# A change to a kernel

A Trainium2 kernel in raw Bass. Each change is traced through the code before it is run; then its result is given, and at the end why.

## The inputs

From the reference program:

~~~python
D_MODEL = 1024
BATCH = 1
SEQ = 512
DEPTH = 1
DEC_BATCH = 8
DEC_SEQ = 4
PAST_LEN = 4096
PAGE_SIZE = 128
ML_HEADS = 4
ML_DK = 128
ML_DV = 128
GLA_HEADS = 4
GLA_DK = 64
GLA_DV = 128
GLA_RANK = 16
GLA_TAU = 16.0
MIX_WIDTH = ML_HEADS * ML_DV + GLA_HEADS * GLA_DV
CHUNK = 64
N_MEM = 256
XA_HEADS = 4
XA_DH = D_MODEL // XA_HEADS
D_FF = 2816
EPS = 1e-6
IN_SIZES = (ML_HEADS * ML_DK, ML_HEADS * ML_DK, ML_HEADS * ML_DV, ML_HEADS, ML_HEADS, ML_HEADS * ML_DV,
            GLA_HEADS * GLA_DK, GLA_HEADS * GLA_DK, GLA_HEADS * GLA_DV, GLA_RANK, GLA_HEADS * GLA_DV)
D_IN = sum(IN_SIZES)
kernel_name = 'hymba_mlstm_gla_macaron_memxattn_step'
~~~

The reference program's inputs, by name, type and shape:

~~~text
x_prompt: float32 [1, 512, 1024]
x_sample: float32 [8, 4, 1024]
mem_prompt: float32 [1, 256, 1024]
cache_mem_k: float32 [1, 8, 256, 4, 256]
cache_mem_v: float32 [1, 8, 256, 4, 256]
state_mlstm_c: float32 [1, 8, 4, 128, 128]
state_mlstm_n: float32 [1, 8, 4, 128]
state_mlstm_m: float32 [1, 8, 4]
state_gla_s: float32 [1, 8, 4, 64, 128]
ffn1_norm_g: float32 [1, 1024]
ffn1_w_gate: float32 [1, 1024, 2816]
ffn1_w_up: float32 [1, 1024, 2816]
ffn1_w_down: float32 [1, 2816, 1024]
mix_norm_g: float32 [1, 1024]
w_in: float32 [1, 1024, 3608]
mlstm_b_i: float32 [1, 4]
mlstm_b_f: float32 [1, 4]
mlstm_out_g: float32 [1, 512]
gla_w_a2: float32 [1, 16, 256]
gla_b_a: float32 [1, 256]
gla_out_g: float32 [1, 512]
w_out: float32 [1, 1024, 1024]
xattn_norm_g: float32 [1, 1024]
mem_norm_g: float32 [1, 1024]
xattn_w_q: float32 [1, 1024, 1024]
xattn_w_k: float32 [1, 1024, 1024]
xattn_w_v: float32 [1, 1024, 1024]
xattn_w_o: float32 [1, 1024, 1024]
ffn2_norm_g: float32 [1, 1024]
ffn2_w_gate: float32 [1, 1024, 2816]
ffn2_w_up: float32 [1, 1024, 2816]
ffn2_w_down: float32 [1, 2816, 1024]
final_norm_g: float32 [1024]
~~~

## The kernel

This version passes the check below. Parts that the changes do not touch are left out, as marked.

~~~python
import concourse.bass as bass
from concourse import mybir
from contextlib import ExitStack
D = 1024
ND = D // 128
TP, B, TS = 512, 8, 4
NS = B * TS
T = TP + NS
HT = T // 2
FF = 2816
NF = FF // 128
H, DK, DV, GK = 4, 128, 128, 64
L = 128
NC = TP // L
MEM = 256
EPS = 1e-6
RANK = 16
LEVELS = 6
TAU = 16.0
Z_GA, Z_GATE, Z_GQ, Z_GK, Z_GV, Z_MQ, Z_MK, Z_MV, Z_MO, Z_GG, NZ = 0, 1, 2, 4, 6, 10, 14, 18, 22, 26, 30
COL_MQ, COL_MI, COL_MF, COL_MO, COL_GQ, COL_GA, COL_GG = 0, 1536, 1540, 1544, 2056, 3080, 3096
C_ID, C_ONE, C_LEVEL, C_CAUSAL = 0, 128, 256, 256 + (LEVELS + 1) * 64
C_RESTART = C_CAUSAL + 128
C_SCAUSAL = C_RESTART + T
C_OWN = C_SCAUSAL + NS
N_CONST = C_OWN + B
G_FFN1, G_MIX, G_XA, G_MEM, G_FFN2, G_FIN, G_ML, G_GLA, G_BA, N_GAIN = 0, 8, 16, 24, 32, 40, 48, 52, 56, 58
KV_RING = 5
LOG_EXP = "natural_log_exp_and_others"
UNIT = 1024
F32, F32R = mybir.dt.float32, mybir.dt.float32r
ALU, ACT, AX = mybir.AluOpType, mybir.ActivationFunctionType, mybir.AxisListType
def build(nc, a, o):
    ctx = ExitStack()
    with ctx:
        sems = {}
        def sem(name):
            if name not in sems:
                sems[name] = ctx.enter_context(nc.semaphore(name))
            return sems[name]
        base = (nc.sbuf_base + 63) // 64 * 64
        AT_X = base
        AT_XN = AT_X + ND * T * 4
        AT_H = AT_XN + 2 * ND * T * 4
        AT_W = AT_H + 2 * NF * T * 4
        AT_MISC = AT_W + 8 * UNIT * 4
        END = AT_MISC + 32000
        def at(name, shape, offset, dt=F32):
            size = 4
            for n in shape[1:]:
                size *= n
            assert offset + size <= END, name
            return nc.alloc_sbuf_tensor_at(name, shape, dt, offset=offset), (offset + size + 31) // 32 * 32
# ... lines 54 to 75 left out
        AT_SQ = p
# ... lines 77 to 92 left out
        xs_nat, p = at("xs_nat", [NS, D], p)
        gain_rows, p = at("gain_rows", [N_GAIN, 128], p)
        mem_gain, p = at("mem_gain", [ND, 128], p)
        mem_f, p = at("mem_f", [128, ND, MEM], p)
        mem_hi, p = at("mem_hi", [128, ND, MEM], p, F32R)
        mem_lo, p = at("mem_lo", [128, ND, MEM], p, F32R)
        mem_sq, p = at("mem_sq", [128, D], p)
        kv_out = []
        for n in range(2):
            t_, p = at(f"kv_out{n}", [128, 2, 512], p)
            kv_out.append(t_)
        assert p <= AT_W
        z, p = at("z", [128, NZ, T], AT_H)
        rows, p = at("rows", [H, 8, T], p)
        R_U, R_W, R_B, R_M, R_WI, R_EM, R_WL, R_T = range(8)
        decay, p = at("decay", [128, 2, T], p)
        gla_a, p = at("gla_a", [128, NC, H, L], p)
        assert p <= AT_W
        lv_q, lv_k = [], []
        p = AT_H + NZ * T * 4
        for n in range(2):
            t_, p = at(f"lv_q{n}", [128, 2, T], p)
            lv_q.append(t_)
            t_, p = at(f"lv_k{n}", [128, 2, T], p)
            lv_k.append(t_)
        assert p <= AT_H + NZ * T * 4 + 8 * T * 4
        lv_e, p = at("lv_e", [128, 2, T], AT_SQ)
        lv_acc, p = at("lv_acc", [128, NC, H, 64], p)
        lv_tmp, p = at("lv_tmp", [128, NC, H, 64], p)
        assert p <= AT_SQ + 6 * T * 4
        p = AT_XN
        v_tok, p = at("v_tok", [128, H, DV], p)
        kw_tok, p = at("kw_tok", [128, H, DK], p)
        gk_tok, p = at("gk_tok", [128, 2, 128], p)
        gv_tok, p = at("gv_tok", [128, H, DV], p)
        hinv = [at(f"hinv{n}", [128, 2, TP], p + n * 2 * TP * 4)[0] for n in range(2)]
        ew, p = at("ew", [128, H, L], p)
        pw, p = at("pw", [128, H, L], p)
        q_in, p = at("q_in", [128, H, L], p)
        den, p = at("den", [128, H, L], p)
        ucol, p = at("ucol", [128, 2 * H], p)
        il, p = at("il", [128, H], p)
        ring = []
        for n in range(H - 1):
            t_, p = at(f"ring{n}", [128, B, DV], p)
            ring.append(t_)
        ring.append(at(f"ring{H - 1}", [128, B, DV], AT_H)[0])
        s_ta = hf[1][0:NS, 0:12 * NS].rearrange("p (n r k t) -> p n r k t", n=3, r=2, k=2)
        s_a = hf[1][0:NS, 12 * NS:16 * NS].rearrange("p (h t) -> p h t", h=H)
# ... lines 142 to 191 left out
        ps = ctx.enter_context(nc.psum_tensor("ps", [128, 8, 512], F32))
        gg_sig = [sq[0], sig[0], sq[1], sig[1]]
        S_DECAY = 7
        S_DIFF = [9 + 2 * n for n in range(LEVELS + 1)]
        S_QK = [k + 1 for k in S_DIFF]
        S_SCORES = [9] + [k + 2 for k in S_DIFF]
        S_SUM = S_SCORES[-1] + 1
        S_IN, S_OUT, S_ROWS = S_SUM + 1, S_SUM + 2, S_SUM + 3
# ... lines 200 to 205 left out
        own_rows = const[0:2 * NS, C_OWN:C_OWN + B]
        def level_mask(n):
            return const[:, C_LEVEL + 64 * n:C_LEVEL + 64 * n + 64]
        def pair(buf):
            q = 2 * (buf % 4)
            return ps[:, q:q + 2, 0:HT]
        def k_banks(n):
            q = (0, 2, 5)[n % 3]
            return ps[:, q:q + 2, :].rearrange("p b (k m) -> p (b k) m", k=2)
        def head(j):
            return z[:, Z_MQ + j, :] if j < H else z[:, Z_GV + j - H, :]
        def heads_of(tile, n):
            return tile[:, H * NS * n:H * NS * (n + 1)].rearrange("p (h t) -> p h t", h=H)
        def halves(t2d):
            return t2d.rearrange("p (h t) -> p h t", h=2)
        U_KV, B_KV = 0, 0
# ... lines 222 to 226 left out
        U_IN, B_IN = U_DN1 + 3 * ND, B_N2 + 1
        U_OUT, B_OUT = U_IN + NZ, B_IN + NZ
        B_N3 = B_OUT + ND
        assert B_IN % 4 == 2
        U_XQ, B_XQ = U_OUT + ND, B_N3 + 1
        U_XO, B_XO = U_XQ + ND, B_XQ + ND
# ... lines 233 to 236 left out
        U_END = U_DN2 + 3 * ND
        def by_row(w):
            return w[0].rearrange("(kt p) c -> p kt c", p=128)
# ... lines 240 to 245 left out
        DN_K = [(0, 8), (8, 15), (15, 22)]
# ... lines 247 to 250 left out
        def _(sp):
# ... lines 252 to 254 left out
            sp.dma_start(mem_nat[:, :, :], a["mem_prompt"][0].rearrange("(mb p) c -> p mb c", p=128))\
              .then_inc(sem("mem_in"), 16)
            def load(slot, src, free):
                if free is not None:
                    sp.wait_ge(lo_done, free)
                kts, cols = src.shape[1], src.shape[2]
                dst = raw[slot][:, 0:kts * cols].rearrange("p (k c) -> p k c", k=kts)
                sp.dma_start(dst, src).then_inc(raw_ready[slot], 16)
            for u in range(16):
                w, c, kt = (wk, wv)[u // 8], (u // 4) % 2, 2 * (u % 4)
# ... lines 265 to 268 left out
            def load_up(n, u0):
                with sp.Fori(0, NF // 2) as i:
                    for k in range(4):
                        w = (gate, up)[k % 2][n]
                        load((u0 + k) % 4, w[:, :, bass.ds(i * 256 + 128 * (k // 2), 128)], i * 4 + (u0 + k - 3))
            def load_down(n, u0):
                with sp.Fori(0, 2) as i:
                    for k in range(12):
                        lo, hi = DN_K[k % 3]
                        load((u0 + k) % 4, down[n][:, lo:hi, bass.ds(i * 512 + 128 * (k // 3), 128)],
                             i * 12 + (u0 + k - 3))
            def load_blocks(w, u0, bodies, col, step=512):
                with sp.Fori(0, bodies) as i:
                    for k in range(4):
                        load((u0 + k) % 4, w[:, :, bass.ds(i * step + (col + 128 * k), 128)], i * 4 + (u0 + k - 3))
# ... lines 284 to 301 left out
        def _(pool):
            steps = [0]
            def link(ins):
                steps[0] += 1
                ins.then_inc(sem("pool_chain"), 1)
                pool.wait_ge(sem("pool_chain"), steps[0])
            pool.dma_start(xs_nat[:, :], a["x_sample"].rearrange("b t d -> (b t) d")).then_inc(sem("xs_in"), 16)
            pool.dma_start(const[:, C_LEVEL:], a["consts"][:, C_LEVEL:]).then_inc(sem("small_in"), 16)
            pool.dma_start(sel[:, :, :], a["sel"].rearrange("h (k p) -> h k p", k=H)).then_inc(sem("small_in"), 16)
            pool.dma_start(a2w[:, :], a["gla_w_a2"][0]).then_inc(sem("small_in"), 16)
            pool.dma_start(gate_b[0:H, :], a["mlstm_b_i"].rearrange("a h -> h a")).then_inc(sem("small_in"), 16)
            pool.dma_start(gate_b[32:32 + H, :], a["mlstm_b_f"].rearrange("a h -> h a")).then_inc(sem("small_in"), 16)
            pool.dma_start(m0[:, :], a["state_mlstm_m"][0].rearrange("b h -> h b"),
                           allow_slow_non_contiguous=True).then_inc(sem("small_in"), 16)
            for n in range(4):
                pool.wait_ge(sem("evac"), (1, 2, 4, 5)[n])
                dst = (mem_k_out, mem_v_out)[n // 2][:, :, 512 * (n % 2):512 * (n % 2) + 512]
                pool.dma_start(dst, kv_out[n % 2][:, :, :]).then_inc(sem(f"kv_stored{n % 2}"), 16)
            pool.wait_ge(sem("evac"), B_IN)
            pool.memset(gla_a[64:128, :, :, 0:64], 0.0).then_inc(sem("zeros_set"), 1)
            pool.wait_ge(sem("zeros_set"), 1)
            for n in range(1, LEVELS):
                pool.wait_ge(sem("lv_masked"), n + 1)
                pool.tensor_tensor(lv_acc[:, :, :, :], lv_acc[:, :, :, :], lv_tmp[:, :, :, :], ALU.add)\
                    .then_inc(sem("lv_added"), 1)
            c_in = a["state_mlstm_c"][0].rearrange("b h k v -> h k b v")
            s_in = a["state_gla_s"][0].rearrange("b (p r) k v -> p (r k) b v", r=2)
            c_out = o["mlstm_c_s"][0].rearrange("b h k v -> h k b v")
            s_out = o["gla_s_s"][0].rearrange("b (p r) k v -> p (r k) b v", r=2)
            def load_state(n):
                src = c_in[n] if n < H else s_in[n - H]
                pool.dma_start(ring[n % H][:, :, :], src).then_inc(sem(f"state_in{n % H}"), 16)
            pool.wait_ge(sem("pe_unit"), U_IN + NZ)
            pool.memset(s_st[:, :, :], 0.0).then_inc(sem("zeros_set"), 1)
            pool.wait_ge(sem("zeros_set"), 2)
            pool.wait_ge(sem("levels_done"), 1)
            pool.dma_start(s_nrow[:, :], a["state_mlstm_n"][0].rearrange("b h k -> (b h) k"))\
                .then_inc(sem("n_in"), 16)
            pool.wait_ge(sem("rows_made"), 1)
            for n in range(H):
                load_state(n)
            for c in range(NC + 1):
                pool.wait_ge(sem("w_exp"), c + 1)
                if c < NC:
                    pool.tensor_tensor(ew[:, :, :], ew[:, :, :], causal.unsqueeze(1).broadcast_to([128, H, L]),
                                       ALU.mult).then_inc(sem("w_masked"), 1)
                else:
                    pool.tensor_tensor(ew[0:NS, :, 0:NS], ew[0:NS, :, 0:NS],
                                       s_causal.unsqueeze(1).broadcast_to([NS, H, NS]), ALU.mult)\
                        .then_inc(sem("w_masked"), 1)
            pool.wait_ge(sem("kw_done"), NC + 1)
# ... lines 353 to 368 left out
            for n in range(H + 2):
                pool.wait_ge(sem("upd_free"), n + 1)
                dst = c_out[n] if n < H else s_out[n - H]
                pool.dma_start(dst, ring[n % H][:, :, :]).then_inc(sem(f"state_out{n % H}"), 16)
                if n + H < H + 2:
                    pool.wait_ge(sem(f"state_out{n % H}"), 16)
# ... lines 375 to 381 left out
            for n in range(18):
# ... lines 383 to 393 left out
                else:
                    src = (a["cache_mem_k"], a["cache_mem_v"])[n // 10][0, (n - 2) % 8]\
                        .rearrange("(mb p) h d -> p mb (h d)", p=128)
                pool.dma_start(kv[n % KV_RING][:, :, :], src).then_inc(sem(f"kv_in{n % KV_RING}"), 16)
            for c in range(NC):
                pool.wait_ge(sem("y_copied"), c + 1)
# ... lines 400 to 404 left out
        def _(act):
# ... lines 406 to 408 left out
            def link(ins):
                steps[0] += 1
                ins.then_inc(sem("act_chain"), 1)
                act.wait_ge(sem("act_chain"), steps[0])
            def split(u0, i=0, per=0):
                act.wait_ge(raw_ready[u0 % 4], 16 * (u0 // 4 + 1) + i * (4 * per))
                if u0 >= 2:
                    act.wait_ge(pe_unit, i * per + (u0 - 1))
                act.activation(w_hi[u0 % 2][:, :], raw[u0 % 4][:, :], ACT.Copy).then_inc(sem("hi_done"), 1)
            def square(r, src, ready, value, i=0, per=0):
                act.wait_ge(ready, value)
                if r >= 2:
                    act.wait_ge(sem("acc_done"), i * per + (r - 1))
                act.activation(sq[r % 2][:, :], src, ACT.Square).then_inc(sem("sq_done"), 1)
            def norm_inverse(g, buf):
                act.preload_act_table_set(LOG_EXP)
                act.wait_ge(sem("norm_mm"), g + 1)
                act.activation(halves(sig[0][:, :]), pair(buf), ACT.Ln, bias=EPS, scale=1.0 / D).then_inc(evac, 1)
                act.wait_ge(evac, buf + 1)
                act.activation(rinv[:, :], sig[0][:, :], ACT.Exp, scale=-0.5).then_inc(sem("norm_inv"), 1)
            def norm_hi(g, d):
                act.wait_ge(sem("xf_done"), 8 * g + d + 1)
                act.activation(xn_hi[:, d, :], hf[d % 2][:, :], ACT.Copy).then_inc(sem("xnh_done"), 1)
            def norm(g, buf):
                norm_inverse(g, buf)
                for d in range(ND):
                    norm_hi(g, d)
# ... lines 436 to 455 left out
            def kv_evac(n, buf, last_unit):
                act.wait_ge(pe_unit, last_unit + 1)
                if n >= 2:
                    act.wait_ge(sem(f"kv_stored{n % 2}"), 16)
                act.activation(kv_out[n % 2][:, 0, :], ps[:, 2 * (buf % 4), :], ACT.Copy, scale=mem_r[:, 0, 0:1])
                act.activation(kv_out[n % 2][:, 1, :], ps[:, 2 * (buf % 4) + 1, :], ACT.Copy,
                               scale=mem_r[:, 0, 1:2]).then_inc(evac, 1)
# ... lines 463 to 497 left out
                def body(i, splits):
                    for k in range(12):
                        if k % 3 == 2:
                            d = k // 3
                            square(r0 + d, x[:, bass.ds(i * 4 + d, 1), :].rearrange("p a t -> p (a t)"), evac,
                                   i * 4 + (b0 + d + 1), i, 4)
                        if k < splits:
                            split(u0 + k + 2, i, 12)
# ... lines 506 to 516 left out
            def residual(u0, b0, r0):
                with act.Fori(0, 2) as i:
                    for k in range(4):
                        square(r0 + k, x[:, bass.ds(i * 4 + k, 1), :].rearrange("p a t -> p (a t)"), evac,
                               i * 4 + (b0 + k + 1), i, 4)
                        split(u0 + k + 2, i, 4)
# ... lines 523 to 528 left out
            def level_exp(n):
                act.wait_ge(sem("lv_diff"), n)
                link(act.activation(lv_e[:, :, :], lv_e[:, :, :], ACT.Abs))
                act.activation(lv_e[:, :, :], lv_e[:, :, :], ACT.Exp, scale=-1.0 / TAU).then_inc(sem("lv_exp"), 1)
            for k in range(NZ):
                split(U_IN + k + 2)
                if k == S_DECAY:
                    act.wait_ge(sem("y_decay"), 1)
                    link(act.activation(lv_e[:, :, :], decay[:, :, :], ACT.Abs))
                    link(act.activation(lv_e[:, :, :], lv_e[:, :, :], ACT.Exp, scale=-1.0))
                    act.activation(lv_e[:, :, :], lv_e[:, :, :], ACT.Ln, bias=1.0).then_inc(sem("log_decay"), 1)
                if k in S_DIFF:
                    level_exp(S_DIFF.index(k) + 1)
                if k == S_SUM:
                    act.wait_ge(sem("lv_qk"), LEVELS + 1)
                    act.activation(lv_e[:, :, :], decay[:, :, :], ACT.Exp, scale=1.0 / TAU).then_inc(sem("in_exp"), 1)
                if k == S_IN:
                    act.wait_ge(sem("in_diff"), 1)
                    act.activation(lv_e[:, :, :], lv_e[:, :, :], ACT.Exp, scale=1.0 / TAU).then_inc(sem("in_exp"), 1)
                if k == S_IN:
                    act.wait_ge(sem("y_rows"), 1)
# ... lines 550 to 600 left out
            def head_squares(n):
                for j in (2 * n, 2 * n + 1):
                    if n:
                        act.wait_ge(sem("hn_mm"), j - 1)
                    act.activation(sq[j % 2][:, 0:TP], head(j)[:, 0:TP], ACT.Square).then_inc(sem("hn_sq"), 1)
            def head_inverse(n, mms, src, dst):
                act.wait_ge(sem("hn_mm"), mms)
                act.activation(dst, src, ACT.Ln, bias=EPS, scale=1.0 / DV).then_inc(sem("hn_root"), 1)
                act.wait_ge(sem("hn_root"), n + 1)
                act.activation(dst, dst, ACT.Exp, scale=-0.5).then_inc(sem("hn_inv"), 1)
            head_squares(0)
            for n in range(H):
# ... lines 613 to 633 left out
            with act.Fori(0, 2) as i:
                for k in range(4):
                    split(U_XQ + k + 2, i, 4)
            def exp_rows(n_mx, heads, scores, dst):
                for h in range(heads):
                    ins = act.activation(dst(h), scores(h), ACT.Exp, bias=xmx[:, h:h + 1], scale=1.0 / 16,
                                         accum_out=xmx[:, 4 + h:5 + h])
                ins.then_inc(sem("x_exp"), 1)
# ... lines 642 to 644 left out
            def prompt_exp(tb):
                act.wait_ge(sem("x_max"), tb + 1)
                if tb >= 2:
                    act.wait_ge(sem("pT_mm"), tb - 1)
                sc = ps[:, 4 * (tb % 2):4 * (tb % 2) + 2, :].rearrange("p b (k m) -> p (b k) m", k=2)
                exp_rows(tb, H, lambda h: sc[:, h, :], lambda h: prob[tb % 2][:, h, :])
# ... lines 651 to 681 left out
        def _(dve):
            pe_unit, evac = sem("pe_unit"), sem("evac")
            steps = [0]
            def link(ins):
                steps[0] += 1
                ins.then_inc(sem("dve_chain"), 1)
                dve.wait_ge(sem("dve_chain"), steps[0])
            def split(u0, i=0, per=0):
                dve.wait_ge(sem("hi_done"), i * per + (u0 + 1))
                dve.tensor_tensor(w_lo[u0 % 2][:, :], raw[u0 % 4][:, :], w_hi[u0 % 2][:, :].bitcast(F32),
                                  ALU.subtract).then_inc(sem("lo_done"), 1)
            def add_square(r, i=0, per=0):
                dve.wait_ge(sem("sq_done"), i * per + (r + 1))
                if r:
                    dve.wait_ge(sem("acc_done"), i * per + r)
                dve.tensor_tensor(acc[:, :], acc[:, :], sq[r % 2][:, :], ALU.add).then_inc(sem("acc_done"), 1)
            def norm_scale(g, gain, d):
                if d == 0:
                    dve.wait_ge(sem("norm_inv"), g + 1)
                if d == 2:
                    dve.memset(acc[:, :], 0.0)
                if d < ND:
                    if d >= 2:
                        dve.wait_ge(sem("xnl_done"), 8 * g + d - 1)
                    dve.scalar_tensor_tensor(out=hf[d % 2][:, :], in0=x[:, d, :],
                                             scalar=gains[:, gain + d:gain + d + 1], in1=rinv[:, :], op0=ALU.mult,
                                             op1=ALU.mult).then_inc(sem("xf_done"), 1)
                if d >= 1:
                    dve.wait_ge(sem("xnh_done"), 8 * g + d)
                    dve.tensor_tensor(xn_lo[:, d - 1, :], hf[(d - 1) % 2][:, :], xn_hi[:, d - 1, :].bitcast(F32),
                                      ALU.subtract).then_inc(sem("xnl_done"), 1)
            def norm(g, gain):
                for d in range(ND + 1):
                    norm_scale(g, gain, d)
# ... lines 716 to 718 left out
            for d in range(ND):
                dve.wait_ge(sem("memT_mm"), 2 * (d // 2) + 2)
                dve.tensor_scalar(mem_f[:, d, :], ps[:, d // 2, MEM * (d % 2):MEM * (d % 2) + MEM],
                                  gains[:, G_MEM + d:G_MEM + d + 1], None, ALU.mult).then_inc(sem("mem_f_done"), 1)
            for n in range(2):
                dve.wait_ge(sem("mem_hi_done"), n + 1)
# ... lines 725 to 767 left out
            def add_block(d, buf, scale):
                dve.scalar_tensor_tensor(out=halves(x[:, d, :].rearrange("p a t -> p (a t)")), in0=pair(buf),
                                         scalar=scale, in1=halves(x[:, d, :].rearrange("p a t -> p (a t)")),
                                         op0=ALU.mult, op1=ALU.add).then_inc(evac, 1)
            def ffn_down(u0, b0, r0, last):
                def body(i, i0, splits):
                    for k in range(12):
                        if k % 3 == 2:
                            d = k // 3
                            dve.wait_ge(pe_unit, i * 12 + (u0 + 12 * i0 + k + 1))
                            at_d = bass.ds(i * 4 + (4 * i0 + d), 1) if not i0 else slice(4 * i0 + d, 4 * i0 + d + 1)
                            add_block(at_d, b0 + 4 * i0 + d, 0.5)
                            add_square(r0 + 4 * i0 + d, i, 4)
                        if k < splits:
                            split(u0 + 12 * i0 + k + 2, i, 12)
# ... lines 783 to 788 left out
            def residual(u0, b0, r0):
                with dve.Fori(0, 2) as i:
                    for k in range(4):
                        dve.wait_ge(pe_unit, i * 4 + (u0 + k + 1))
                        add_block(bass.ds(i * 4 + k, 1), b0 + k, 1.0)
                        add_square(r0 + k, i, 4)
                        split(u0 + k + 2, i, 4)
# ... lines 796 to 799 left out
            norm(1, G_MIX)
            def row(r, lo=0, hi=T):
                return rows[:, r, lo:hi]
            def by_chunk(r):
                return rows[:, r, 0:TP].rearrange("p (c t) -> p c t", c=NC)
            def by_seq(r):
                return rows[:, r, TP:T].rearrange("p (b t) -> p b t", b=B)
            def make_decay():
                dve.wait_ge(sem("log_decay"), 1)
                link(dve.scalar_tensor_tensor(out=lv_e[:, :, :], in0=decay[:, :, :], scalar=0.0, in1=lv_e[:, :, :],
                                              op0=ALU.min, op1=ALU.subtract))
                for n in range(2):
                    ins = dve.tensor_tensor_scan(decay[:, n, :], restart, lv_e[:, n, :], 0.0, ALU.mult, ALU.add)
                link(ins)
            def level_diff(n):
                half = 1 << (n - 1)
                if n >= 2:
                    dve.wait_ge(sem("lv_qk"), n - 1)
                if half <= 16:
                    dst = lv_e[:, :, :].rearrange("p f t -> p (f t)").rearrange("p (b t) -> p b t", t=2 * half)
                    src = decay[:, :, :].rearrange("p f t -> p (f t)").rearrange("p (b t) -> p b t", t=2 * half)
                    dve.tensor_tensor(dst, src, src[:, :, half - 1:half].broadcast_to(list(src.shape)),
                                      ALU.subtract).then_inc(sem("lv_diff"), 1)
                else:
                    dst = lv_e[:, :, 0:TP].rearrange("p f (b t) -> p f b t", t=2 * half)
                    src = decay[:, :, 0:TP].rearrange("p f (b t) -> p f b t", t=2 * half)
                    dve.tensor_tensor(dst, src, src[:, :, :, half - 1:half].broadcast_to(list(src.shape)),
                                      ALU.subtract).then_inc(sem("lv_diff"), 1)
            def level_qk(n):
                if n >= 3:
                    dve.wait_ge(sem("lv_mm"), n - 1)
                dve.wait_ge(sem("lv_exp"), n)
                if n <= 2:
                    dve.tensor_tensor(s_lv[:, n - 1, 0, :, :], z[:, Z_GQ:Z_GQ + 2, TP:T], lv_e[:, :, TP:T], ALU.mult)
                    dve.tensor_tensor(s_lv[:, n - 1, 1, :, :], z[:, Z_GK:Z_GK + 2, TP:T], lv_e[:, :, TP:T], ALU.mult)
                dve.tensor_tensor(lv_q[n % 2][:, :, 0:TP], z[:, Z_GQ:Z_GQ + 2, 0:TP], lv_e[:, :, 0:TP], ALU.mult)
                dve.tensor_tensor(lv_k[n % 2][:, :, 0:TP], z[:, Z_GK:Z_GK + 2, 0:TP], lv_e[:, :, 0:TP], ALU.mult)\
                   .then_inc(sem("lv_qk"), 1)
            def level_masked(m):
                dve.wait_ge(sem("lv_mm"), m + 1)
                if m >= 2:
                    dve.wait_ge(sem("lv_added"), m - 1)
                for r in range(2):
                    dst = (lv_acc if m == 0 else lv_tmp)[:, :, r::2, :]
                    src = ps[:, 4 + 2 * (m % 2) + r, :].rearrange("p (c k t) -> p c k t", c=NC, k=2)
                    mask = level_mask(m).unsqueeze(1).unsqueeze(1).broadcast_to([128, NC, 2, 64])
                    ins = dve.tensor_tensor(dst, src, mask, ALU.mult)
                ins.then_inc(sem("lv_masked"), 1)
            def level_sum():
                dve.wait_ge(sem("lv_added"), LEVELS - 1)
                dve.wait_ge(sem("lv_masked"), LEVELS + 1)
                dve.wait_ge(sem("zeros_set"), 1)
                for lo in (0, 64):
                    dve.tensor_tensor(gla_a[lo:lo + 64, :, :, lo:lo + 64], lv_acc[lo:lo + 64, :, :, :],
                                      lv_tmp[lo:lo + 64, :, :, :], ALU.add)
                dve.wait_ge(sem("lv_mm"), LEVELS + 2)
                m = LEVELS + 1
                for r in range(2):
                    ins = dve.tensor_scalar(gla_a[0:64, :, r::2, 64:128],
                                            ps[0:64, 4 + 2 * (m % 2) + r, :].rearrange("p (c k t) -> p c k t", c=NC, k=2),
                                            GK ** -0.5, None, ALU.mult)
                link(ins)
                for r in range(2):
                    ins = dve.tensor_tensor(s_ta[:, :, r, :, :],
                                            ps[0:NS, 4 + r, 0:3 * 2 * NS].rearrange("p (n k t) -> p n k t", n=3, k=2),
                                            const[0:NS, C_LEVEL:C_LEVEL + 192].rearrange("p (n t) -> p n t", n=3)
                                            [:, :, 0:NS].unsqueeze(2).broadcast_to([NS, 3, 2, NS]), ALU.mult)
                link(ins)
                s_a_v = s_a[:, :, :].rearrange("p (k r) t -> p r k t", r=2)
                link(dve.tensor_tensor(s_a_v, s_ta[:, 0, :, :, :], s_ta[:, 1, :, :, :], ALU.add))
                link(dve.tensor_tensor(s_a_v, s_a_v, s_ta[:, 2, :, :, :], ALU.add))
            e_last = hf[0][:, 0:2 * (NC + B)].rearrange("p (f n) -> p f n", f=2)
            def into_chunk():
                dve.wait_ge(sem("in_exp"), 1)
                dve.scalar_tensor_tensor(out=z[:, Z_GQ:Z_GQ + 2, :], in0=z[:, Z_GQ:Z_GQ + 2, :],
                                         scalar=GK ** -0.5, in1=lv_e[:, :, :], op0=ALU.mult, op1=ALU.mult)
                dve.tensor_copy(e_last[:, :, 0:NC], lv_e[:, :, L - 1:TP:L])
                link(dve.tensor_copy(e_last[:, :, NC:NC + B], lv_e[:, :, TP + TS - 1:T:TS]))
                for n in range(2):
                    src = decay[:, n, 0:TP].rearrange("p (c t) -> p c t", c=NC)
# ... lines 880 to 885 left out
            def out_of_chunk():
                dve.wait_ge(sem("in_exp"), 2)
                dve.tensor_tensor(z[:, Z_GK:Z_GK + 2, :], z[:, Z_GK:Z_GK + 2, :], lv_e[:, :, :], ALU.mult)\
                   .then_inc(sem("levels_done"), 1)
# ... lines 890 to 904 left out
            def make_weight_rows():
                dve.tensor_tensor(row(R_U), row(R_U), row(R_B), ALU.subtract)
                dve.tensor_tensor(row(R_W), row(R_B), row(R_M), ALU.subtract)
                dve.tensor_copy(by_chunk(R_WI)[:, 1:NC, :],
                                by_chunk(R_M)[:, 0:NC - 1, L - 1:L].broadcast_to([H, NC - 1, L]))
                link(dve.tensor_copy(by_seq(R_WI), m0[:, :].unsqueeze(2).broadcast_to([H, B, TS])))
                dve.tensor_tensor(row(R_WI), row(R_WI), row(R_W), ALU.add)
                dve.tensor_tensor(by_chunk(R_WL), by_chunk(R_U), by_chunk(R_W)[:, :, L - 1:L].broadcast_to([H, NC, L]),
                                  ALU.add)
                dve.tensor_tensor(by_seq(R_WL), by_seq(R_U), by_seq(R_W)[:, :, TS - 1:TS].broadcast_to([H, B, TS]),
                                  ALU.add).then_inc(sem("rows_made"), 1)
            for k in range(NZ):
                dve.wait_ge(pe_unit, U_IN + k + 1)
# ... lines 918 to 945 left out
            def gla_gate(j):
                dve.wait_ge(sem("gg_sig"), j + 1)
                dve.tensor_tensor(z[:, Z_GG + j, :], z[:, Z_GG + j, :], gg_sig[j][:, :], ALU.mult)
# ... lines 949 to 992 left out
                    dve.wait_ge(sem("zeros_set"), 2)
# ... lines 994 to 1023 left out
            def own_values(u):
                if u >= 2:
                    dve.wait_ge(sem("upd_mm"), u - 1)
                if u == H:
                    dve.wait_ge(sem("pair_made"), 1)
                m = NS if u < H else 2 * NS
                src = v_tok[0:NS, u, :] if u < H else gv_pair[:, u - H, :]
                dve.tensor_tensor(v_own[u % 2][0:m, :, :], src.unsqueeze(1).broadcast_to([m, B, DV]),
                                  own_rows[0:m, :].unsqueeze(2).broadcast_to([m, B, DV]), ALU.mult)\
                   .then_inc(sem("v_own"), 1)
            def in_banks(t3d):
                return t3d.rearrange("p b v -> p (b v)").rearrange("p (k f) -> p k f", k=2)
# ... lines 1036 to 1060 left out
            dve.tensor_tensor(s_n2[:, :, :].rearrange("p b h -> p h b"),
                              ps[:, 3, 256:256 + H * B].rearrange("p (h b) -> p h b", h=H),
                              s_n2[:, :, :].rearrange("p b h -> p h b"), ALU.add).then_inc(sem("n2_done"), 1)
            dve.wait_ge(sem("n2_mm"), 1)
            dve.tensor_copy(s_nrow2[:, :], ps[0:NS, 3, 384:384 + DK]).then_inc(sem("n_new"), 1)
            chunk_heads(c, n)
            def gated(j, lo, hi):
                og = z[:, Z_MO + j, lo:hi] if j < H else z[:, Z_GG + j - H, lo:hi]
                gc = G_ML + j if j < H else G_GLA + j - H
                return dve.scalar_tensor_tensor(out=head(j)[:, lo:hi], in0=head(j)[:, lo:hi],
                                                scalar=gains[:, gc:gc + 1], in1=og, op0=ALU.mult, op1=ALU.mult)
            def prompt_heads(n):
                for j in (2 * n, 2 * n + 1):
                    dve.wait_ge(sem("hn_sq"), j + 1)
                    ins = gated(j, 0, TP)
                link(ins)
                dve.wait_ge(sem("hn_inv"), n + 1)
                for j in (2 * n, 2 * n + 1):
                    dve.tensor_tensor(head(j)[:, 0:TP], head(j)[:, 0:TP], hinv[n % 2][:, j % 2, :], ALU.mult)\
                       .then_inc(sem("hn_y"), 1)
# ... lines 1081 to 1109 left out
            norm(2, G_XA)
            dve.wait_ge(sem("xnl_done"), 8 * 3)
            dve.memset(q_pad[:, :, :, :], 0.0)
            with dve.Fori(0, 2) as i:
# ... lines 1114 to 1118 left out
            def softmax_max(scores, heads):
                link(dve.tensor_reduce(xmx[:, 8:8 + heads], scores, AX.X, ALU.max))
                dve.tensor_scalar(xmx[:, 0:heads], xmx[:, 8:8 + heads], -1.0 / 16, None, ALU.mult)\
                   .then_inc(sem("x_max"), 1)
            def softmax_scale(k, pr, heads):
                dve.wait_ge(sem("x_exp"), k + 1)
                link(dve.reciprocal(xmx[:, 8:8 + heads], xmx[:, 4:4 + heads]))
                for h in range(heads):
                    ins = dve.tensor_scalar(pr[:, h, :], pr[:, h, :], xmx[:, 8 + h:9 + h], None, ALU.mult)
                ins.then_inc(sem("p_ready"), 1)
# ... lines 1129 to 1131 left out
            def prompt_softmax(tb):
                q = 4 * (tb % 2)
                dve.wait_ge(sem("sc_mm"), tb + 1)
                softmax_max(ps[:, q:q + 2, :].rearrange("p b (k m) -> p (b k) m", k=2), H)
                softmax_scale(tb, prob[tb % 2], H)
# ... lines 1137 to 1180 left out
            dve.wait_ge(sem("norm_inv"), 5)
# ... lines 1182 to 1185 left out
        def _(pe):
            pe_unit, evac, lo_done = sem("pe_unit"), sem("evac"), sem("lo_done")
            def mm(out, lhsT, rhs, start=True, stop=True):
                return pe.matmul(out, lhsT, rhs, start=start, stop=stop)
# ... lines 1190 to 1214 left out
            def norm(g, buf):
                pe.wait_ge(sem("acc_done"), 8 * (g + 1))
                if buf >= 4:
                    pe.wait_ge(evac, buf - 3)
                mm(pair(buf)[:, 0, :], ones, acc[:, 0:HT])
                mm(pair(buf)[:, 1, :], ones, acc[:, HT:T]).then_inc(sem("norm_mm"), 1)
            for u in range(16):
# ... lines 1222 to 1242 left out
                if u < ND:
                    transpose_x(u)
            def unit(u, buf, hi, lo, k0, nk, first, last, only=None, made=None, base_=0):
                for j in (range(nk) if only is None else (only,)):
                    wh = w_hi[u % 2][:, 128 * j:128 * j + 128]
                    wl = w_lo[u % 2][:, 128 * j:128 * j + 128]
                    for n, (w, m) in enumerate(((wh, hi), (wl, hi), (wh, lo))):
                        if made is not None and n in (0, 2):
                            pe.wait_ge(made[n // 2], base_ + j + 1)
                        for half in range(2):
                            ins = mm(ps[:, 2 * (buf % 4) + half, 0:HT], w, m[:, k0 + j, half * HT:(half + 1) * HT],
                                     first and j == 0 and n == 0, last and j == nk - 1 and n == 2)
                if only is None or only == nk - 1:
                    ins.then_inc(pe_unit, 1)
            LAG = 2
            XN_MADE = (sem("xnh_done"), sem("xnl_done"))
            def first_two(u0, b0, made, base_):
                pe.wait_ge(lo_done, u0 + 2)
                pe.wait_ge(evac, b0)
                for d in range(ND + LAG):
                    if d < ND:
                        unit(u0, b0, xn_hi, xn_lo, 0, 8, True, True, d, made, base_)
                    if d >= LAG:
                        unit(u0 + 1, b0 + 1, xn_hi, xn_lo, 0, 8, True, True, d - LAG)
            def blocks(u0, b0, bodies, made=None, base_=0):
                def step(k, i=0):
                    pe.wait_ge(lo_done, i * 4 + (u0 + k + 1))
                    pe.wait_ge(evac, i * 4 + (b0 + k - 3))
                    unit(u0 + k, b0 + k, xn_hi, xn_lo, 0, 8, True, True)
# ... lines 1272 to 1279 left out
            def ffn_down(n, u0, b0):
                with pe.Fori(0, 2) as i:
                    for k in range(12):
                        pe.wait_ge(lo_done, i * 12 + (u0 + k + 1))
                        if k % 3 == 0:
                            pe.wait_ge(evac, i * 4 + (b0 + k // 3 - 3))
                        lo, hi = DN_K[k % 3]
                        if k < 3:
                            pe.wait_ge(sem("hl_done"), NF * n + hi)
                        unit(u0 + k, b0 + k // 3, h_hi, h_lo, lo, hi - lo, k % 3 == 0, k % 3 == 2)
            blocks(U_UP1, B_UP1, NF // 2, XN_MADE, 0)
            ffn_down(0, U_DN1, B_DN1)
            norm(1, B_N2)
            first_two(U_IN, B_IN, XN_MADE, 8)
            def decay_product():
                pe.wait_ge(evac, B_IN + Z_GV)
                pe.wait_ge(sem("small_in"), 16 * 6)
                for n in range(2):
                    for half in range(2):
                        ins = mm(ps[:, 4 + 2 * n + half, 0:HT], a2w[:, 128 * n:128 * n + 128],
                                 z[0:RANK, Z_GA, half * HT:(half + 1) * HT])
                ins.then_inc(sem("a2_mm"), 1)
            def level_scores(n):
                if n == 0:
                    q_, k_ = z[:, Z_GQ:Z_GQ + 2, :], z[:, Z_GK:Z_GK + 2, :]
                    pe.wait_ge(evac, B_IN + Z_GV)
                    pe.wait_ge(sem("y_decay"), 1)
                else:
                    q_, k_ = lv_q[n % 2][:, :, :], lv_k[n % 2][:, :, :]
                    pe.wait_ge(sem("lv_qk"), n)
                if n >= 2:
                    pe.wait_ge(sem("lv_masked"), n - 1)
                for r in range(2):
                    rr = slice(64 * r, 64 * r + 64)
                    bank = 4 + 2 * (n % 2) + r
                    for c in range(NC):
                        for pr in range(2):
                            at_ = (c * 2 + pr) * 64
                            if n <= LEVELS:
                                for j in range(2):
                                    tt = slice(c * L + 64 * j, c * L + 64 * j + 64)
                                    ins = mm(ps[64 * j:64 * j + 64, bank, at_:at_ + 64], k_[rr, pr, tt],
                                             q_[rr, pr, tt])
                            else:
                                ins = mm(ps[0:64, bank, at_:at_ + 64], k_[rr, pr, c * L:c * L + 64],
                                         q_[rr, pr, c * L + 64:c * L + 128])
                if n == LEVELS + 1:
                    pe.wait_ge(sem("lv_masked"), n)
                    for m in range(3):
                        for r in range(2):
                            rr = slice(64 * r, 64 * r + 64)
                            for pr in range(2):
                                at_ = (m * 2 + pr) * NS
                                k_ = s_lv[rr, m - 1, 1, pr, :] if m else z[rr, Z_GK + pr, TP:T]
                                q_ = s_lv[rr, m - 1, 0, pr, :] if m else z[rr, Z_GQ + pr, TP:T]
                                ins = mm(ps[0:NS, 4 + r, at_:at_ + NS], k_, q_)
                ins.then_inc(sem("lv_mm"), 1)
            for k in range(2, NZ):
                pe.wait_ge(lo_done, U_IN + k + 1)
                pe.wait_ge(evac, B_IN + k - (3 if k < Z_GV else 1))
                unit(U_IN + k, B_IN + k if k < Z_GV else k % 2, xn_hi, xn_lo, 0, 8, True, True)
                if k == S_DECAY - 1:
                    decay_product()
                if k in S_SCORES:
                    level_scores(S_SCORES.index(k))
            def chunk_first(c, n):
                t0 = c * L
                tt = slice(t0, t0 + n)
                if c == 0:
                    pe.wait_ge(sem("levels_done"), 1)
                    pe.wait_ge(sem("rows_exp"), 3)
                    pe.wait_ge(evac, B_IN + NZ)
                else:
                    pe.wait_ge(sem("heads_done"), c)
                    pe.wait_ge(sem("gla_out"), c)
                def spread(bank, r):
                    for h in range(H):
                        ins = mm(ps[:, bank, h * n:h * n + n], sel[:, h, :], rows[:, r, tt])
                    ins.then_inc(sem("pe_a"), 1)
# ... lines 1359 to 1367 left out
                if c:
                    pe.wait_ge(sem("chunk_done"), c)
                def to_tokens(bank, zb, blocks_):
                    for h in range(blocks_):
                        ins = pe.transpose(ps[0:n, bank, h * 128:h * 128 + 128], z[:, zb + h, tt], ident)
                    ins.then_inc(sem("pe_a"), 1)
# ... lines 1374 to 1426 left out
            def update(u, keys):
                pe.wait_ge(sem("v_own"), u + 1)
                if u == 1:
                    pe.wait_ge(sem("pair_made"), 1)
                if u >= 2:
                    pe.wait_ge(sem("upd_free"), u - 1)
                q = 4 + 2 * (u % 2)
                vo = v_own[u % 2][0:NS if u < H else 2 * NS, :, :].rearrange("p b v -> p (b v)")
                mm(ps[:, q, :], keys, vo[:, 0:512])
                mm(ps[:, q + 1, :], keys, vo[:, 512:1024]).then_inc(sem("upd_mm"), 1)
# ... lines 1437 to 1456 left out
            pe.wait_ge(sem("il_s_done"), 1)
            def head_sum(n, dst, squares):
                pe.wait_ge(sem("hn_sq"), n + 1)
                if n >= 2:
                    pe.wait_ge(sem("hn_root"), n // 2)
                mm(dst, ones, squares).then_inc(sem("hn_mm"), 1)
            pe.wait_ge(sem("rows_filled"), 2)
            for pr in range(2):
# ... lines 1465 to 1485 left out
            def k_ready(n):
                pe.wait_ge(sem("kT_act"), n)
                pe.wait_ge(sem("kT_dve"), n)
# ... lines 1489 to 1496 left out
            def scores(tb):
                q = 4 * (tb % 2)
                if tb >= 2:
                    pe.wait_ge(sem("av_lo"), tb - 1)
                for h in range(H):
                    for dd in range(2):
                        ins = mm(ps[:, q + h // 2, MEM * (h % 2):MEM * (h % 2) + MEM],
                                 xq[:, 2 * h + dd, tb * 128:tb * 128 + 128], kT[0][:, 2 * h + dd, :], dd == 0, dd == 1)
                ins.then_inc(sem("sc_mm"), 1)
# ... lines 1506 to 1525 left out
            def transpose_sample_k(b):
                buf = b + 2
                pe.wait_ge(sem(f"kv_in{buf % KV_RING}"), 16 * (buf // KV_RING + 1))
                for half in range(2):
                    n = 2 * b + half
                    if n >= 3:
                        pe.wait_ge(sem("kT_dve" if half == 0 else "kT_act"), (n - 3) // 2 + 2)
                    for k in range(4 * half, 4 * half + 4):
                        for mb in range(2):
                            ins = pe.transpose(k_banks(n)[:, k % 4, 128 * mb:128 * mb + 128],
                                               kv[buf % KV_RING][:, mb, k * 128:k * 128 + 128], ident)
                    ins.then_inc(sem("kT_mm"), 1)
# ... lines 1538 to 1583 left out
_INS = ["x_prompt", "x_sample", "mem_prompt", "cache_mem_k", "cache_mem_v", "state_mlstm_c", "state_mlstm_n",
# ... lines 1585 to 1588 left out
_OUTS = [("y_prompt", (1, TP, D)), ("y_sample", (B, TS, D)), ("mem_k", (1, 1, MEM, H, D // H)),
# ... lines 1590 to 1615 left out
def kernel(**inputs):
# ... lines 1617 to 1624 left out
    for name, value in given.items():
        arrays[f"in_{name}"] = value
        a[name] = nc.dram_tensor(f"in_{name}", value.shape, _mybir.dt.from_np(value.dtype), kind="ExternalInput").ap()
    for name, shape in _OUTS:
        o[name] = nc.dram_tensor(f"out_{name}", shape, _mybir.dt.float32, kind="ExternalOutput").ap()
# ... lines 1630 to 1633 left out
~~~

## The check

Each version is built for the chip and then run in the instruction-level simulator with its race detector on. The run must end, and the outputs must be finite and agree with the reference within bounds. A version can fail by a data race, a semaphore race, a deadlock, NaN or inf, wrong values, a read of memory that it has not written, or a refusal by the build. The simulator fills memory that was never written with NaN and refuses most reads of bytes that still belong to an earlier tile.

## Change 1, to the kernel above

~~~diff
--- before.py
+++ after.py
@@ -108,17 +108,14 @@
         decay, p = at("decay", [128, 2, T], p)
         gla_a, p = at("gla_a", [128, NC, H, L], p)
         assert p <= AT_W
-        lv_q, lv_k = [], []
+        lv_qk = []
         p = AT_H + NZ * T * 4
         for n in range(2):
-            t_, p = at(f"lv_q{n}", [128, 2, T], p)
-            lv_q.append(t_)
-            t_, p = at(f"lv_k{n}", [128, 2, T], p)
-            lv_k.append(t_)
+            t_, p = at(f"lv_qk{n}", [128, 4, TP], p)
+            lv_qk.append(t_)
         assert p <= AT_H + NZ * T * 4 + 8 * T * 4
         lv_e, p = at("lv_e", [128, 2, T], AT_SQ)
         lv_acc, p = at("lv_acc", [128, NC, H, 64], p)
-        lv_tmp, p = at("lv_tmp", [128, NC, H, 64], p)
         assert p <= AT_SQ + 6 * T * 4
         p = AT_XN
         v_tok, p = at("v_tok", [128, H, DV], p)
@@ -320,10 +317,8 @@
             pool.wait_ge(sem("evac"), B_IN)
             pool.memset(gla_a[64:128, :, :, 0:64], 0.0).then_inc(sem("zeros_set"), 1)
             pool.wait_ge(sem("zeros_set"), 1)
-            for n in range(1, LEVELS):
-                pool.wait_ge(sem("lv_masked"), n + 1)
-                pool.tensor_tensor(lv_acc[:, :, :, :], lv_acc[:, :, :, :], lv_tmp[:, :, :, :], ALU.add)\
-                    .then_inc(sem("lv_added"), 1)
+            pool.wait_ge(sem("xnl_done"), 2 * ND)
+            pool.memset(lv_acc[:, :, :, :], 0.0).then_inc(sem("acc_zeroed"), 1)
             c_in = a["state_mlstm_c"][0].rearrange("b h k v -> h k b v")
             s_in = a["state_gla_s"][0].rearrange("b (p r) k v -> p (r k) b v", r=2)
             c_out = o["mlstm_c_s"][0].rearrange("b h k v -> h k b v")
@@ -832,26 +827,28 @@
                 if n <= 2:
                     dve.tensor_tensor(s_lv[:, n - 1, 0, :, :], z[:, Z_GQ:Z_GQ + 2, TP:T], lv_e[:, :, TP:T], ALU.mult)
                     dve.tensor_tensor(s_lv[:, n - 1, 1, :, :], z[:, Z_GK:Z_GK + 2, TP:T], lv_e[:, :, TP:T], ALU.mult)
-                dve.tensor_tensor(lv_q[n % 2][:, :, 0:TP], z[:, Z_GQ:Z_GQ + 2, 0:TP], lv_e[:, :, 0:TP], ALU.mult)
-                dve.tensor_tensor(lv_k[n % 2][:, :, 0:TP], z[:, Z_GK:Z_GK + 2, 0:TP], lv_e[:, :, 0:TP], ALU.mult)\
+                dve.tensor_tensor(lv_qk[n % 2][:, :, :].rearrange("p (a f) t -> p a f t", a=2),
+                                  z[:, Z_GQ:Z_GQ + 4, 0:TP].rearrange("p (a f) t -> p a f t", a=2),
+                                  lv_e[:, :, 0:TP].unsqueeze(1).broadcast_to([128, 2, 2, TP]), ALU.mult)\
                    .then_inc(sem("lv_qk"), 1)
             def level_masked(m):
                 dve.wait_ge(sem("lv_mm"), m + 1)
-                if m >= 2:
-                    dve.wait_ge(sem("lv_added"), m - 1)
-                for r in range(2):
-                    dst = (lv_acc if m == 0 else lv_tmp)[:, :, r::2, :]
-                    src = ps[:, 4 + 2 * (m % 2) + r, :].rearrange("p (c k t) -> p c k t", c=NC, k=2)
-                    mask = level_mask(m).unsqueeze(1).unsqueeze(1).broadcast_to([128, NC, 2, 64])
-                    ins = dve.tensor_tensor(dst, src, mask, ALU.mult)
-                ins.then_inc(sem("lv_masked"), 1)
+                if m == 0:
+                    dve.wait_ge(sem("acc_zeroed"), 1)
+                else:
+                    dve.wait_ge(sem("lv_masked"), m)
+                bank = 4 + 2 * (m % 2)
+                mask = level_mask(m).bitcast(mybir.dt.uint32).unsqueeze(1).unsqueeze(1)
+                dve.copy_predicated(lv_acc[:, :, :, :].rearrange("p c (k r) t -> p r (c k) t", r=2),
+                                    mask.broadcast_to([128, 2, 2 * NC, 64]),
+                                    ps[:, bank:bank + 2, :].rearrange("p r (q t) -> p r q t", t=64))\
+                   .then_inc(sem("lv_masked"), 1)
             def level_sum():
-                dve.wait_ge(sem("lv_added"), LEVELS - 1)
                 dve.wait_ge(sem("lv_masked"), LEVELS + 1)
                 dve.wait_ge(sem("zeros_set"), 1)
                 for lo in (0, 64):
-                    dve.tensor_tensor(gla_a[lo:lo + 64, :, :, lo:lo + 64], lv_acc[lo:lo + 64, :, :, :],
-                                      lv_tmp[lo:lo + 64, :, :, :], ALU.add)
+                    dve.tensor_scalar(gla_a[lo:lo + 64, :, :, lo:lo + 64], lv_acc[lo:lo + 64, :, :, :],
+                                      GK ** -0.5, None, ALU.mult)
                 dve.wait_ge(sem("lv_mm"), LEVELS + 2)
                 m = LEVELS + 1
                 for r in range(2):
@@ -1305,24 +1302,24 @@
                     pe.wait_ge(evac, B_IN + Z_GV)
                     pe.wait_ge(sem("y_decay"), 1)
                 else:
-                    q_, k_ = lv_q[n % 2][:, :, :], lv_k[n % 2][:, :, :]
+                    q_, k_ = lv_qk[n % 2][:, 0:2, :], lv_qk[n % 2][:, 2:4, :]
                     pe.wait_ge(sem("lv_qk"), n)
                 if n >= 2:
                     pe.wait_ge(sem("lv_masked"), n - 1)
-                for r in range(2):
-                    rr = slice(64 * r, 64 * r + 64)
-                    bank = 4 + 2 * (n % 2) + r
-                    for c in range(NC):
-                        for pr in range(2):
-                            at_ = (c * 2 + pr) * 64
-                            if n <= LEVELS:
-                                for j in range(2):
-                                    tt = slice(c * L + 64 * j, c * L + 64 * j + 64)
+                for c in range(NC):
+                    for pr in range(2):
+                        at_ = (c * 2 + pr) * 64
+                        for j in range(2 if n <= LEVELS else 1):
+                            for r in range(2):
+                                rr = slice(64 * r, 64 * r + 64)
+                                bank = 4 + 2 * (n % 2) + r
+                                tt = slice(c * L + 64 * j, c * L + 64 * j + 64)
+                                if n <= LEVELS:
                                     ins = mm(ps[64 * j:64 * j + 64, bank, at_:at_ + 64], k_[rr, pr, tt],
                                              q_[rr, pr, tt])
-                            else:
-                                ins = mm(ps[0:64, bank, at_:at_ + 64], k_[rr, pr, c * L:c * L + 64],
-                                         q_[rr, pr, c * L + 64:c * L + 128])
+                                else:
+                                    ins = mm(ps[0:64, bank, at_:at_ + 64], k_[rr, pr, tt],
+                                             q_[rr, pr, c * L + 64:c * L + 128])
                 if n == LEVELS + 1:
                     pe.wait_ge(sem("lv_masked"), n)
                     for m in range(3):
~~~

### Trace

1. The diff, hunk by hunk.
   - Allocation: `lv_q`/`lv_k` ([128, 2, T] each, two of each) become two `lv_qk` tiles of [128, 4, TP]. `lv_tmp` goes, and `lv_acc` keeps its offset.
   - Pool: the `lv_added` loop goes. A wait on `xnl_done` >= 16, a memset of `lv_acc` and an increment of `acc_zeroed` arrive.
   - VectorE: `level_qk` does q and k in one op. `level_masked` becomes one `copy_predicated` over two PSUM banks, chained by `lv_masked`. `level_sum` scales `lv_acc` by `GK ** -0.5`.
   - PE: `level_scores` reads `lv_qk`, and the r loop moves innermost.

2. Space. One `lv_qk` is 4*512*4 = 8192 bytes, so two are 16384, against an allowance of 8*544*4 = 17408. `lv_e` is 4352 bytes and `lv_acc` is 4*4*64*4 = 4096, so they end at AT_SQ + 8448, below 13056. Both asserts hold.

3. Index of the merged product. `z[:, Z_GQ:Z_GQ + 4, 0:TP]` is blocks 2..5, where Z_GQ = 2 and Z_GK = 4. With a=2, a=0 is q and a=1 is k. `lv_e` [128, 2, TP] repeats over a. Each operand has three free dims, as the previous masking op had. PE takes 0:2 as q and 2:4 as k, which matches.

4. Can `lv_qk` be overwritten while PE reads it? `level_qk(3)` writes slot 1 after `lv_mm` >= 2, so scores 0 and 1 are complete. `level_qk(7)` waits for 6, so scores(5), the last user of slot 1, is complete. Slot 0 is alike: n=4 waits for 3, which is scores(2). `lv_e` is overwritten by `level_diff(n)` only after `lv_qk` >= n-1, raised by the last VectorE op of the earlier level. The `s_lv` products stand before that op on the same engine. Closed.

5. Masked-copy shapes. `lv_acc` strides are c 256, h 64, t 1. With h = 2k + r, k has stride 128 and r has stride 64. Merging (c k) gives 256 = 2*128, a single stride, so the output is [128, 2, 8, 64]. The source `ps[:, bank:bank+2, :]` is r (stride 512), q (8), t (64). PE writes at `(c * 2 + pr) * 64`, so q = 2c + pr and head = 2*pr + r, which equals the old `r::2` placement. The mask [128, 64] becomes [128, 1, 1, 64] and is broadcast to [128, 2, 8, 64]. Shapes agree.

6. Legality of operands. VectorE reads PSUM for one tensor input only; the mask is in SBUF and the output is 4-byte in SBUF. The Trainium skill's PSUM page allows at most one PSUM tensor input, which this meets. Its advanced-details page states that one instruction may read multiple PSUM banks. The mask is an fp32 pattern viewed as uint32, the same element size, starting at partition 0. No second SBUF tensor starts in another quadrant.

7. Does the copy keep the values? Before, each level was multiplied by a mask, the levels were summed, and no factor was applied in `level_sum`; the neighbouring cross block uses `GK ** -0.5`. The old diagonal blocks thus needed 0.125 from the mask. The new code copies where mask bits are nonzero (0.125 is 0x3E000000) and multiplies by 0.125 afterwards, which is exact as a power of two. Replacing addition by overwriting is equal only if the masks are disjoint. Level 0 uses the undecayed product, right only for the diagonal, and level n covers pairs split at half = 1 << (n-1), from 1 to 32. Each causal pair in a 64-block has exactly one such level. `_constants` is left out, but the old sum required this. Unmasked entries stay at the memset zero.

8. Could the source hold non-finite values at rejected positions? `level_exp` takes Abs and then Exp with a negative scale, so the factors are at most 1. Every one of the 8 column groups in both banks and both partition halves is written for n <= 6. Closed.

9. Who initialises `lv_acc`, and is the memset early enough and late enough? Early side: `level_masked(0)` waits `acc_zeroed` >= 1. Pool reaches the memset after `evac` >= B_IN and `xnl_done` >= 16. Both come from norm 1, which needs nothing from the level work, so no cycle forms. Late side: the region overlays square/sigmoid scratch. `sig[0]` is read by the Exp that raises `norm_inv`; squares are read before `acc_done`; `rinv` is last read by the op raising `xf_done`. ScalarE waits for that, raises `xnh_done`, VectorE waits for it and raises `xnl_done` to 16. The chain orders all of these before the memset. The exact overlay lines are left out, as are some VectorE actions in the first input units; some use of that scratch between norm 1 and level 0 may not be shown.

10. The accumulator chain. `level_masked(m)` for m >= 1 waits `lv_masked` >= m: 1 for m=1, 3 for m=3, 6 for m=6. The last makes it 7, and `level_sum` waits for LEVELS + 1 = 7. No increment of `lv_added` is awaited any more in printed code.

11. PSUM reuse. scores(2) writes banks 4,5 after `lv_masked` >= 1, so masked(0) has read both. scores(6) waits for 5, meaning masked(4). scores(7) writes banks 6,7 after 6, meaning masked(5), and its sample part writes banks 4,5 after 7. The single masked copy reads both banks before its one increment. Input units from Z_GV use `k % 2`, which is banks 0..3.

12. New PE order. Neighbours now alternate between row tiles at partitions 0 and 64, whose outputs go to `bank` and `bank + 1`. The skill's PSUM page warns about different row tiles in one bank; here r fixes the bank, so they differ. From the cross block to the sample part, bank 7 with r=1 is followed by bank 4 with r=0. Every product is a whole start/stop group, so clearing bits loses no partial sum. For n=7, j runs over 0 only and `tt` is c*128..c*128+64, as before.

13. Waits lost with Pool's loop. Pool formerly reached the `s_st` memset after `lv_masked` >= 6. It still waits `pe_unit` >= U_IN + NZ. The last unit follows scores(7) at k = 23 in PE order, which itself waited for `lv_masked` 7. The state loads also wait for `levels_done`. Ordering is retained.

14. Weighing. No fault follows from the printed lines. The riskiest new access is Pool's early memset of `lv_acc`; `pool.wait_ge(sem("xnl_done"), 2 * ND)` closes it against norm scratch, and `acc_zeroed` closes it against the first copy. Residual doubt lies in the omitted scratch users and in builder rules for the predicated copy. The forecast is a pass.

Verdict before the run: it passes the check (chance of passing: 82 in 100).

### Result

The version passed the check. It also gave the right result on a Trainium2 chip.

## Why change 1 passed

A near version failed with a data race:

~~~text
RaceCondition: Single-core race (core 0)
WRITE(lv_acc_97) without proper synchronization with prior op WRITE(hf0_69) which is DVE instruction #223, but this WRITE is only synchronized with DVE instructions through #221.
[cut]
~~~

From that version to this one:

~~~diff
--- before.py
+++ after.py
@@ -318,4 +318,5 @@
             pool.memset(gla_a[64:128, :, :, 0:64], 0.0).then_inc(sem("zeros_set"), 1)
             pool.wait_ge(sem("zeros_set"), 1)
+            pool.wait_ge(sem("xnl_done"), 2 * ND)
             pool.memset(lv_acc[:, :, :, :], 0.0).then_inc(sem("acc_zeroed"), 1)
             c_in = a["state_mlstm_c"][0].rearrange("b h k v -> h k b v")
~~~

`lv_acc` is laid over scratch that norm 1 still uses, and Pool now clears it early. Pool's older gate, `pool.wait_ge(sem("evac"), B_IN)`, is met by the `ACT.Ln` in `norm_inverse`, since `B_IN` is `B_N2 + 1`. At that point VectorE has yet to write the scaled blocks `hf[d % 2]` of norm 1.

The near version had only that gate and the `zeros_set` wait. Its message names exactly this: `WRITE(lv_acc_97)` against `WRITE(hf0_69)`, DVE instruction #223, with synchronisation only through #221.

The added `pool.wait_ge(sem("xnl_done"), 2 * ND)` waits for 16, the last subtraction of `norm(1, G_MIX)`. That subtraction follows every `hf` write, and it waits for `xnh_done` 16, so ScalarE's reads are over too. On the other side `dve.wait_ge(sem("acc_zeroed"), 1)` keeps the first predicated copy behind the memset, and `lv_masked` orders each copy after the previous one.

The deciding rule comes from the code and the message: memory reused by another engine under another name needs a wait that covers the last access under the old name. The values hold because overwriting replaces a sum of disjoint masks, and the factor moves to `level_sum`.

The trace in hindsight. The forecast was right. Step 9 decided it: the chain from `xf_done` through `xnh_done` to `xnl_done` at 16 orders the memset behind norm 1. Step 9 named only square and sigmoid scratch and `rinv`, and did not name `hf0`, the buffer in the message; its chain covers that buffer nevertheless. It rested on left-out lines for the overlay and for VectorE's early input units. Step 7 rested on the unprinted masks being disjoint, step 14 left the builder's rules for the predicated copy open. The pass settles the builder's acceptance and shows no race in the omitted scratch users; the correct outputs, on the chip too, support the masks.

To carry over. When the first write to overlaid scratch moves to another engine and earlier in time, find the last access under every old name and check that the awaited semaphore value comes after it, not merely after the start of the same phase.
